# A change to a kernel

A Trainium2 kernel in raw Bass for eight cores. Each change is traced through the code before it is run; then its result is given, and at the end why.

## The inputs

From the reference program:

~~~python
D_MODEL = 1024
BATCH = 2
SEQ = 8192
DEPTH = 2
CHUNK = 64
N_MIXERS = 2
CONV_WIDTH = 3
N_HEADS = 16
HEAD_DIM = D_MODEL // N_HEADS
LEFT_CHUNKS = 8
BAND = (LEFT_CHUNKS + 1) * CHUNK
MAX_REL_DIST = 256
N_REL = 2 * MAX_REL_DIST + 1
D_FF = (((8 * D_MODEL + 2) // 3 + 255) // 256) * 256
N_CONV_LAYERS = (DEPTH + N_MIXERS - 1) // N_MIXERS
N_ATTN_LAYERS = DEPTH // N_MIXERS
N_ADA = 6
RMS_EPS = 1e-6
NEG_INF = -1e30
def setup_inputs(seed: int = 0) -> dict:
    key = jax.random.key(seed)
    ks = jax.random.split(key, 14)
    f32 = jnp.float32
    sd = D_MODEL ** -0.5
    x = jax.random.normal(ks[0], (BATCH, SEQ, D_MODEL), f32)
    c = jax.random.normal(ks[1], (BATCH, D_MODEL), f32)
    ada_w = jax.random.normal(ks[2], (DEPTH, D_MODEL, N_ADA * D_MODEL), f32) * (0.5 * sd)
    ada_b = jax.random.normal(ks[3], (DEPTH, N_ADA * D_MODEL), f32) * 0.02
    norm_gains = 1.0 + 0.02 * jax.random.normal(ks[4], (DEPTH, 4, D_MODEL), f32)
    conv_w_in = jax.random.normal(ks[5], (N_CONV_LAYERS, D_MODEL, 3 * D_MODEL), f32) * sd
    conv_w = jax.random.normal(ks[6], (N_CONV_LAYERS, CONV_WIDTH, D_MODEL), f32) * (CONV_WIDTH ** -0.5)
    conv_w_out = jax.random.normal(ks[7], (N_CONV_LAYERS, D_MODEL, D_MODEL), f32) * sd
    attn_w_qkv = jax.random.normal(ks[8], (N_ATTN_LAYERS, D_MODEL, 3 * D_MODEL), f32) * sd
    attn_rel_bias = jax.random.normal(ks[9], (N_ATTN_LAYERS, N_HEADS, N_REL), f32) * 0.1
    attn_w_out = jax.random.normal(ks[10], (N_ATTN_LAYERS, D_MODEL, D_MODEL), f32) * sd
    ffn_w_gate_up = jax.random.normal(ks[11], (DEPTH, D_MODEL, 2 * D_FF), f32) * sd
    ffn_w_down = jax.random.normal(ks[12], (DEPTH, D_FF, D_MODEL), f32) * (D_FF ** -0.5)
    return {"x": x, "c": c, "ada_w": ada_w, "ada_b": ada_b, "norm_gains": norm_gains,
            "conv_w_in": conv_w_in, "conv_w": conv_w, "conv_w_out": conv_w_out,
            "attn_w_qkv": attn_w_qkv, "attn_rel_bias": attn_rel_bias, "attn_w_out": attn_w_out,
            "ffn_w_gate_up": ffn_w_gate_up, "ffn_w_down": ffn_w_down}
~~~

## The kernel

This version passes the check below. Parts that the changes do not touch are left out, as marked.

~~~python
import ml_dtypes
import numpy as np
import concourse.bass as bass
import concourse.mybir as mybir
from concourse import bacc
from concourse.bass_utils import run_bass_kernel_spmd
F32 = mybir.dt.float32
BF16 = mybir.dt.bfloat16
AF = mybir.ActivationFunctionType
ALU = mybir.AluOpType
D = 1024
KC = 8
NT = 512
NB = 4
DFF = 2816
JC = 22
NH = 16
TOK_CORE = 2048
HALO = 512
EPS = 1e-6
NEG = -30000.0
N_TILES = 5
N_TOK = N_TILES * NT
# ... lines 24 to 29 stand in the diff
KINDS = ("conv", "ffn0", "attn", "ffn1")
ADA = [("ada", L, v, half) for L in range(2) for v in range(6) for half in range(2)]
FIRST = [("cin", fc) for fc in range(KC)] + [("cout", n) for n in range(2)]
FIRST += [("gu", 0, jp) for jp in range(JC // 2)] + [("down", 0, n, gi) for n in range(2) for gi in range(3)]
SECOND = [(x, n) for x in "kvq" for n in range(2)] + [("aout", n) for n in range(2)]
SECOND += [("gu", 1, jp) for jp in range(JC // 2)] + [("down", 1, n, gi) for n in range(2) for gi in range(3)]
UNITS = ADA + FIRST + SECOND
UNIT_AT = {name: i for i, name in enumerate(UNITS)}
SECOND_AT = {name: i for i, name in enumerate(SECOND)}
def shape_of(name):
    if name[0] == "down":
        return DOWN[name[3]][1], 512
    return KC, 384 if name[0] == "cin" else 512
def down_of(n, chunk, L):
    return ("down", L, n, chunk // 8)
def norm_items(st, blocks=range(NB)):
    return [[("sq", st, b)] for b in blocks], [[("xn", st, b)] for b in blocks]
def conv_items(t):
# ... lines 48 to 50 left out
    more = {fc: [] for fc in range(KC)}
    for b in range(NB):
        more[1 + b].append(("sq", nxt, b))
        more[2 + b].append(("xn", nxt, b))
    if t == 0:
        for half in range(2):
            more[2 + half].append(("ada", 0, 2, half))
    elif t <= 3:
        L, sub = ((0, 1), (1, 0), (1, 1))[t - 1]
        for i in range(6):
            more[i].append(("ada", L, 3 * sub + i // 2, i % 2))
    for fc in range(KC):
        o += [("cin", t, fc)] + more[fc]
    for b in range(NB):
        o += [("tr", nxt, b), ("m2", st, 0, b, 0, KC), ("m2", st, 1, b, 0, KC), ("post", st, b)]
    return o
def ffn0_items(t):
# ... lines 68 to 70 left out
    for j in range(JC):
        o += [("g", st, j), ("u", st, j)]
        if j >= 3 and (j - 3) % 4 == 0 and (j - 3) // 4 < NB:
            o.append(("sq", nxt, (j - 3) // 4))
        if j >= 5 and (j - 5) % 4 == 0 and (j - 5) // 4 < NB:
            o.append(("xn", nxt, (j - 5) // 4))
    for b in range(NB):
        o += [("tr", nxt, b), ("m2", st, 0, b, 0, JC), ("m2", st, 1, b, 0, JC), ("post", st, b)]
    return o
def ffn1_items(t):
    st = ("ffn1", t)
    first = []
    for j in range(JC):
        first += [("g", st, j), ("u", st, j)]
    second = []
    for n in range(2):
        for b in range(NB):
            second += [("m2", st, n, b, 0, 11), ("m2", st, n, b, 11, JC)]
            if n and b:
                second.append(("post", st, b - 1))
    return first, second + [("post", st, NB - 1)]
def heads_items(t, beside):
# ... lines 93 to 99 stand in the diff
            o.append(("T", t, i - 2))
        if 3 <= i < n + 3:
            o.append(("pv", t, i - 3))
            if (i - 3) % 8 == 7:
                o.append(("norm", t, (i - 3) // 8))
        if i >= 4 and (i - 4) % 8 == 7:
            o.append(("tc", t, (i - 4) // 8))
    return o
def kvq_items(t, which):
    o = []
    for x in which:
        if x == "v":
            o += [("v", t, b, n) for n in range(2) for b in range(NB)]
        else:
            o += [(x, t, fc) for fc in range(KC)]
    return o
def attn_items():
    o = kvq_items(0, "kv")
    o[8:8] = [(x, ("attn", 1), b) for b in range(NB) for x in ("sq", "xn")]
    o += [("tr", ("attn", 1), i) for i in range(4)]
    o += kvq_items(1, "kqv")
    for t in range(1, N_TILES):
# ... lines 122 to 124 left out
        if t + 1 < N_TILES:
            nxt = ("attn", t + 1)
            prenorm = [(x, nxt, b) for b in range(NB) for x in ("sq", "xn")]
# ... lines 128 to 132 left out
        for b in range(NB):
            o += [("m2", st, 0, b, 0, KC), ("m2", st, 1, b, 0, KC), ("post", st, b)]
        after = kvq_items(t + 1, "kqv") if t + 1 < N_TILES else []
        for i in range(max(len(after), len(tail))):
            o += after[i:i + 1] + tail[i:i + 1]
        o += [("tr", ff, i) for i in range(4)]
    first, second = ffn1_items(N_TILES - 1)
    return o + first + second
def order():
    st = ("conv", 0)
    o = [("sq", st, 0), ("sq", st, 1), ("xn", st, 0), ("sq", st, 2), ("xn", st, 1), ("sq", st, 3), ("xn", st, 2), ("xn", st, 3)]
    o += [("ada", 0, v, half) for v in range(2) for half in range(2)]
    o += [("pre",)] + [("tr", st, i) for i in range(4)]
    for t in range(N_TILES):
        o += conv_items(t)
# ... lines 148 to 153 stand in the diff
def units_of(item):
    kind = item[0]
    if kind == "ada":
        return [item]
    if kind == "cin":
        return [("cin", item[2])]
    if kind in ("g", "u"):
        return [("gu", LAYER_SUB[item[1][0]][0], item[2] // 2)]
    if kind in ("k", "q"):
        return [(kind, item[2] // 4)]
    if kind == "v":
        return [("v", item[3])]
    if kind == "m2":
        _, st, n, b, c0, c1 = item
# ... lines 168 to 171 left out
        return [("down", LAYER_SUB[st[0]][0], n, gi) for gi, (j0, nj) in enumerate(DOWN) if j0 < c1 and j0 + nj > c0]
# ... lines 173 to 175 left out
class Loads:
    def __init__(self):
        self.key = []
        self.first, self.last, self.slot, self.before = {}, {}, {}, {}
        for i, item in enumerate(ORDER):
            for name in units_of(item):
                key = (name, tile_of(item)) if name in SECOND_AT else (name, None)
                if key not in self.first:
                    self.first[key] = i
                    self.key.append(key)
# ... lines 186 to 188 left out
        for key in self.key:
# ... lines 190 to 206 left out
class Blocks:
    def __init__(self):
        self.key = []
        self.slot, self.before, self.free = {}, {}, {}
        for i, item in enumerate(ORDER):
            if item[0] == "sq" and item[1][0] != "ffn1":
                key = ("pre",) + item[1:]
                self.free[key] = AT[("xn",) + item[1:]]
            elif item[0] == "post":
                key = item
                self.free[key] = i
                if item[1][0] == "attn":
                    self.free[key] = AT[("xn", ("ffn1", item[1][1]), item[2])]
# ... lines 220 to 225 left out
            self.key.append(key)
# ... lines 227 to 231 left out
class Count:
    def __init__(self, name, sem, step, known):
        self.name, self.sem, self.step, self.known = name, sem, step, known
        self.value = 0
        self.after = {}
    def add(self, event):
        self.value += self.step
        self.after[event] = self.value
        return self.step
    def at(self, event):
        return 1 if self.known is None else self.known[self.name][event]
class Waits:
    def __init__(self, engine):
        self.engine = engine
        self.passed = {}
    def wait_ge(self, count, event):
        value = count.at(event)
        if self.passed.get(count.name, 0) < value:
            self.passed[count.name] = value
            self.engine.wait_ge(count.sem, value)
class Banks:
    def __init__(self):
        self.owner = [[] for _ in range(8)]
        self.bank = {}
        self.turn = {}
    def take(self, key, pool):
        i = self.turn.get(pool, 0)
        self.turn[pool] = (i + 1) % len(pool)
        bank = pool[i]
        self.bank[key] = bank
        before, self.owner[bank] = self.owner[bank], [key]
# ... lines 263 to 275 stand in the diff
        self.nc = bacc.Bacc("TRN2", target_bir_lowering=False)
        self.counts = {}
        self.banks = Banks()
        self.declare()
        self.signals()
    def count(self, name, step=1):
        c = Count(name, self.nc.alloc_semaphore(name), step, self.known)
        self.counts[name] = c
        return c
    def dram_in(self, name, shape, dt=F32):
        return self.nc.dram_tensor(name, list(shape), dt, kind="ExternalInput").ap()
    def dram(self, name, shape, dt=F32):
        return self.nc.dram_tensor(name, list(shape), dt, kind="Internal").ap()
    def sb(self, name, shape, dt, at=None):
        size = int(np.prod(shape[1:])) * (4 if dt == F32 else 2)
        if at is None:
            at, self.top = self.top, self.top + -(-size // 32) * 32
            assert self.top <= 229344, (name, self.top)
        return self.nc.alloc_sbuf_tensor_at(name, list(shape), dt, offset=at)
    def declare(self):
# ... lines 296 to 304 left out
        self.bias_t = self.dram_in("bias_t", [NH, 128, 640])
# ... lines 306 to 310 left out
        self.x2 = self.dram("x2", [N_TOK, D])
        self.x3 = self.dram("x3", [N_TOK, D])
        self.wbf = self.dram("wbf", [len(SECOND), 128, KC * 512], BF16)
        self.nbias = self.dram("nbias", [NH, 128, 640])
        self.grow = self.dram("grow", [4, D])
        sb = self.sb
        self.top = 16512
        w0 = self.top
        self.slots = [sb("slot%d" % i, [128, 4096 if i < 15 else 3072], BF16) for i in range(17)]
        at = w0 + 11 * 8192
        self.KT = sb("KT", [128, KC, 2, NT], BF16, at=at)
        self.V = sb("V", [128, 2, NB, D], BF16, at=at + 16384)
        self.QT = sb("QT", [128, KC, NT], BF16, at=at + 32768)
# ... lines 324 to 335 stand in the diff
        self.u = [sb("u%d" % i, [128, 514], F32, at=a0 + 10240 + 2080 * i) for i in range(2)]
        self.brow = sb("brow", [128, 512], F32, at=a0 + 14400)
        self.gnrow = sb("gnrow", [128, 512], F32, at=a0 + 16448)
        self.nb = sb("nb", [128, 640], F32, at=a0 + 18496)
        self.hT = sb("hT", [128, KC, NT], BF16)
        self.xn = sb("xn", [128, NB, D], BF16)
        self.x = sb("x", [128, NX, D], F32)
        self.junk = sb("junk", [128, 512], BF16)
        self.tres = sb("tres", [128, 2, 512], F32)
        self.th = sb("th", [128, 2, 512], F32)
        self.G0 = sb("G0", [128, D], F32)
        self.AB = sb("AB", [128, 2, 2, 2, KC], F32)
        self.col = sb("col", [128, 4], F32)
# ... lines 349 to 355 left out
        self.one = sb("one", [128, 8], F32)
# ... lines 357 to 360 left out
        self.vpre = sb("vpre", [128, 2], F32)
        self.hpre = sb("hpre", [128, KC, 2], BF16)
        self.ones2 = sb("ones2", [128, 128], BF16)
        self.mrow = sb("mrow", [128, 512], BF16)
        self.ps = nc.alloc_psum_tensor("ps", [128, 8, 512], F32)
    def signals(self):
        c = self.count
        self.consts = c("consts", 16)
        self.xpre_in = c("xpre_in", 16)
        self.x_in = [c("x_in%d" % s, 16) for s in range(NX)]
        self.x_out = [c("x_out%d" % s, 16) for s in range(NX)]
        self.w_cast = [c("w_cast%d" % s, 16) for s in range(17)]
        self.w_load = [c("w_load%d" % s, 16) for s in range(RING)]
# ... lines 374 to 380 stand in the diff
        self.G_in = [c("G_in%d" % i, 16) for i in range(2)]
        self.mm = c("mm")
        self.c_tanh = c("c_tanh")
        self.sq_done = c("sq_done")
        self.xn_done = c("xn_done")
        self.hT_done = c("hT_done")
        self.row_copied = c("row_copied")
        self.v_copied = c("v_copied")
        self.t1_done = c("t1_done")
        self.vpre_done = c("vpre_done")
        self.h_sq = c("h_sq")
        self.tanh_done = c("tanh_done")
        self.kq_done = c("kq_done")
# ... lines 394 to 408 left out
        self.z_done = c("z_done")
        self.PT_done = c("PT_done")
        self.sum_inv = c("sum_inv")
        self.norm_done = c("norm_done")
        self.set_done = c("set_done")
        self.ms_done = c("ms_done")
        self.rstd_done = c("rstd_done")
        self.hrstd_done = c("hrstd_done")
        self.nb_done = c("nb_done")
    def st(self, c0, n=1):
        return self.stats[:, c0:c0 + n]
    def pre_col(self, st, b):
        return 8 * KINDS.index(st[0]) + b
    def post_col(self, st, b):
# ... lines 423 to 431 stand in the diff
    def key_of(self, name, item):
        return (name, tile_of(item)) if name in SECOND_AT else (name, None)
    def drained(self, key):
        kind = key[0]
        if kind == "tr":
            return [(self.hT_done, (key[1], 2 * key[2] + 1))]
        if kind == "pre":
            return [(self.hpre_done, KC - 1)]
        if kind == "ada":
            return [(self.gate_done, key)] if key[2] % 3 == 2 else [(self.row_copied, key)]
        if kind == "turn":
            return [(self.col_done if key[1][2] % 3 else self.ab_done, key[1])]
        if kind == "c":
            return [((self.act_done, ("conv", key[1], key[2])), (self.u_done, (key[1], key[2])), (self.v_copied, (key[1], key[2])))[key[3]]]
        if kind == "cp":
            return [(self.carry_done, ("pre", key[1]))]
        if kind == "m2":
            return [(self.tres_done, key[1:])]
        if kind == "g":
            return [(self.s_done, key[1:])]
        if kind == "u":
            return [(self.act_done, key[1:])]
        if kind in ("k", "q"):
            return [(self.kq_done, key)]
# ... lines 456 to 462 stand in the diff
            return [(self.ctx_done, key[1:])]
        return [(self.norm_done, key[1:])]
    def pe_program(self):
        e, w = self.nc.tensor, Waits(self.nc.tensor)
        ps, mm, banks = self.ps, self.mm, self.banks
        def after(keys):
            for key in keys:
                for count, event in self.drained(key):
                    w.wait_ge(count, event)
        def bank_of(key, pool):
            bank, before = banks.take(key, pool)
            after(before)
# ... lines 475 to 483 left out
        def ada(item, main):
# ... lines 485 to 487 left out
            W = unit(item, item)
            bank = bank_of(item, main)
            for kc in range(KC):
                ins = e.matmul(ps[0:1, bank, :], lhsT=self.c_bf[:, kc:kc + 1], rhs=W[:, kc, :], start=(kc == 0), stop=(kc == KC - 1))
            ins.then_inc(mm.sem, mm.add(item))
# ... lines 493 to 497 left out
            for c in range(4):
                ins = e.matmul(ps[:, bank, c:c + 1], lhsT=self.brow[0:1, c * 128:(c + 1) * 128], rhs=self.one[0:1, 0:1], start=True, stop=True)
            ins.then_inc(mm.sem, mm.add(("turn", item)))
        def pre(item):
            w.wait_ge(self.xn_done, "pre")
            bank = bank_of(item, TURN0)
            for kc in range(KC):
                ins = e.transpose(out=self.psb(bank)[:, kc * 128:(kc + 1) * 128], in_=self.act[:, kc // 4, kc % 4 * 128:kc % 4 * 128 + 128],
                                  identity=self.ident[:])
            ins.then_inc(mm.sem, mm.add(item))
        def tr(item, turn):
            _, st, i = item
            w.wait_ge(self.xn_done, (st, NB - 1))
            bank = bank_of(item, turn)
            for kk in range(2):
                kc = 2 * i + kk
                for b in range(NB):
                    ins = e.transpose(out=self.psb(bank)[:, kk * 512 + b * 128:kk * 512 + (b + 1) * 128], in_=self.xn[:, b, kc * 128:(kc + 1) * 128],
                                      identity=self.ident[:])
            ins.then_inc(mm.sem, mm.add(item))
        def hT_mm(key, W, c0, main):
            bank = bank_of(key, main)
            for kc in range(KC):
                ins = e.matmul(ps[:, bank, :], lhsT=W[:, kc, c0:c0 + 128], rhs=self.hT[:, kc, :], start=(kc == 0), stop=(kc == KC - 1))
            ins.then_inc(mm.sem, mm.add(key))
        def cin(item, main):
            _, t, fc = item
            w.wait_ge(self.hT_done, (("conv", t), KC - 1))
            W = unit(("cin", fc), item)
            for g in (2, 1, 0):
                hT_mm(("c", t, fc, g), W, g * 128, main)
            if t == 0:
                w.wait_ge(self.hpre_done, KC - 1)
                bank = bank_of(("cp", fc), main)
                for i, g in enumerate((1, 2)):
                    for kc in range(KC):
                        ins = e.matmul(ps[:, bank, 2 * i:2 * i + 2], lhsT=W[:, kc, g * 128:(g + 1) * 128], rhs=self.hpre[:, kc, :],
                                       start=(kc == 0), stop=(kc == KC - 1))
                ins.then_inc(mm.sem, mm.add(("cp", fc)))
        def m2(item, main):
            _, st, n, b, c0, c1 = item
            last = KC if st[0] in ("conv", "attn") else JC
            key = ("m2", st, n, b)
            bank = bank_of(key, main) if c0 == 0 else banks.bank[key]
            for name in units_of(item):
                W = unit(name, item)
                j0, nj = DOWN[name[3]] if name[0] == "down" else (0, KC)
                for j in range(max(c0, j0), min(c1, j0 + nj)):
# ... lines 546 to 552 left out
                    ins = e.matmul(ps[:, bank, :], lhsT=lhsT, rhs=W[:, j - j0, :], start=(j == 0), stop=(j == last - 1))
            ins.then_inc(mm.sem, mm.add(key if c1 == last else item))
        def gu(item, main):
            kind, st, j = item
            w.wait_ge(self.hT_done, (st, KC - 1))
            W = unit(("gu", LAYER_SUB[st[0]][0], j // 2), item)
            hT_mm(item, W, (j % 2) * 128 + (256 if kind == "u" else 0), main)
        def kq(item, main):
            kind, t, fc = item
            w.wait_ge(self.hT_done, (("attn", t), KC - 1))
            W = unit((kind, fc // 4), item)
            hT_mm(item, W, (fc % 4) * 128, main)
        def v(item, main):
            _, t, b, n = item
            w.wait_ge(self.hT_done, (("attn", t), KC - 1))
            W = unit(("v", n), item)
            bank = bank_of(item, main)
            for kc in range(KC):
# ... lines 571 to 591 stand in the diff
        def turn_p(item):
            _, t, i = item
            w.wait_ge(self.exp_done, (t, i))
            bank = bank_of(item, TURN1)
            for j in range(5):
                ins = e.transpose(out=self.psb(bank)[:, j * 128:(j + 1) * 128], in_=self.P[:, i % 3, j * 128:(j + 1) * 128], identity=self.ident[:])
# ... lines 598 to 604 stand in the diff
                w.wait_ge(self.v_done, (t, NB - 1, 1))
            w.wait_ge(self.PT_done, (t, i))
            c0 = (2 * qb + h % 2) * 64
            for j in range(5):
                kb = qb + j
                rhs = self.V[:, (t - 1) % 2 if kb < NB else t % 2, kb % NB, h * 64:(h + 1) * 64]
                ins = e.matmul(ps[:, PV1[0], c0:c0 + 64], lhsT=self.PT[:, i % 2, j * 128:(j + 1) * 128], rhs=rhs, start=(j == 0), stop=(j == 4))
            ins.then_inc(mm.sem, mm.add(item))
        def turn_ctx(item):
            _, t, hp = item
            w.wait_ge(self.norm_done, (t, hp))
            bank = bank_of(item, TURN1)
            for qb in range(NB):
                ins = e.transpose(out=self.psb(bank)[:, qb * 128:(qb + 1) * 128], in_=self.pair[:, hp % 2, qb * 128:(qb + 1) * 128], identity=self.ident[:])
            ins.then_inc(mm.sem, mm.add(item))
        w.wait_ge(self.consts, "all")
        second = False
        for item in ORDER:
            kind = item[0]
            second = second or kind == "k"
            main, turn = (MAIN1, TURN1) if second else (MAIN0, TURN0)
# ... lines 626 to 641 left out
            elif kind == "S":
                scores(item)
# ... lines 644 to 649 left out
    def act_program(self):
        e, w = self.nc.scalar, Waits(self.nc.scalar)
        ps, mm, bank = self.ps, self.mm, self.banks.bank
        def sq(item):
# ... lines 654 to 662 left out
            e.activation(out=self.xn[:, b, :], in_=self.x[:, s, :], func=AF.Square, scale=1.0 / 32, accum_out=self.st(self.pre_col(st, b))).then_inc(
                self.sq_done.sem, self.sq_done.add((st, b)))
        def xn(item):
            _, st, b = item
            w.wait_ge(self.rstd_done, (st, b))
            e.activation(out=self.xn[:, b, :], in_=self.x[:, BLOCKS.of("pre", st, b), :], func=AF.Copy, scale=self.st(self.pre_col(st, b) + 4)).then_inc(
                self.xn_done.sem, self.xn_done.add((st, b)))
        def pre():
            w.wait_ge(self.xpre_in, "x")
            e.activation(out=self.act[:, 0:2, :], in_=self.tres[:], func=AF.Square, scale=1.0 / 32, accum_out=self.st(152)).then_inc(
                self.sq_done.sem, self.sq_done.add("pre"))
            w.wait_ge(self.rstd_done, "pre")
            e.activation(out=self.act[:, 0:2, :], in_=self.tres[:], func=AF.Copy, scale=self.st(153)).then_inc(
                self.xn_done.sem, self.xn_done.add("pre"))
        def tr(item):
# ... lines 678 to 685 left out
            for kk in range(2):
                kc = 2 * i + kk
                e.activation(out=self.hT[:, kc, :], in_=self.psb(bank[item])[:, kk * 512:(kk + 1) * 512], func=AF.Identity,
                             scale=self.AB[:, L, sub, 0, kc:kc + 1], bias=self.AB[:, L, sub, 1, kc:kc + 1]).then_inc(
                    self.hT_done.sem, self.hT_done.add((st, kc)))
        def ada(item):
# ... lines 692 to 696 left out
            e.copy(out=self.brow[0:1, :], in_=ps[0:1, bank[item], :]).then_inc(self.row_copied.sem, self.row_copied.add(item))
        def cin(item):
# ... lines 699 to 702 left out
            e.copy(out=self.vcopy[:], in_=ps[:, bank[("c", t, fc, 2)], :]).then_inc(self.v_copied.sem, self.v_copied.add((t, fc)))
            if t == 0:
# ... lines 705 to 707 left out
                e.copy(out=self.vpre[:], in_=ps[:, bank[("cp", fc)], 2:4]).then_inc(self.vpre_done.sem, self.vpre_done.add(fc))
# ... lines 709 to 711 left out
            e.activation(out=self.th[:, 0, :], in_=self.u[fc % 2][:, 2:514], func=AF.Copy, scale=self.cw[:, fc, 2:3]).then_inc(
                self.t1_done.sem, self.t1_done.add((t, fc)))
        def m2(item):
            _, st, n, b, c0, c1 = item
            if c1 != (KC if st[0] in ("conv", "attn") else JC):
# ... lines 717 to 722 left out
            e.activation(out=self.junk[:], in_=ps[:, bank[key], :], func=AF.Square, scale=1.0 / 32,
                         accum_out=self.st(self.post_col(st, b) + 4 * n)).then_inc(self.h_sq.sem, self.h_sq.add(key[1:]))
        def gate(item):
            _, st, j = item
            w.wait_ge(mm, item)
            if j >= 2:
                w.wait_ge(self.act_done, (st, j - 2))
            elif st[1] > (0 if st[0] == "ffn0" else 1):
                w.wait_ge(self.act_done, ((st[0], st[1] - 1), JC - 2 + j))
            e.activation(out=self.th[:, j % 2, :], in_=ps[:, bank[item], :], func=AF.Tanh, scale=0.5).then_inc(
                self.tanh_done.sem, self.tanh_done.add((st, j)))
        def kq(item):
            kind, t, fc = item
            w.wait_ge(mm, item)
            if kind == "k":
                ins = e.copy(out=self.KT[:, fc, t % 2, :], in_=ps[:, bank[item], :])
# ... lines 739 to 747 stand in the diff
            e.activation(out=self.P[:, i % 3, :], in_=self.z[:, i % 2, :], func=AF.Exp, bias=self.st(96 + i % 3), scale=-1.0,
                         accum_out=self.st(104 + 8 * (h // 2 % 2) + 2 * qb + h % 2)).then_inc(self.exp_done.sem, self.exp_done.add((t, i)))
        def ctx(item):
            _, t, hp = item
            w.wait_ge(mm, item)
            e.copy(out=self.ctxT[:, hp, :], in_=self.psb(bank[item])[:, 0:512]).then_inc(self.ctx_done.sem, self.ctx_done.add((t, hp)))
        junk = [None]
        tr_before, hT_before, row_before = {}, {}, {}
        turned, taken, row = None, None, None
        for item in ORDER:
            if item[0] == "sq" and item[2] == 0 and turned:
                tr_before[item[1]] = turned
            if item[0] == "tr":
# ... lines 761 to 772 left out
        e.activation(out=self.c_th[:], in_=self.c_sb[:], func=AF.Tanh, scale=0.5).then_inc(self.c_tanh.sem, self.c_tanh.add("c"))
        for item in ORDER:
# ... lines 775 to 777 left out
            elif kind == "xn":
                xn(item)
            elif kind == "pre":
                pre()
            elif kind == "tr":
                tr(item)
            elif kind == "ada":
                ada(item)
            elif kind == "cin":
                cin(item)
            elif kind == "m2":
                m2(item)
            elif kind == "g":
                gate(item)
# ... lines 792 to 798 stand in the diff
        e, w = self.nc.vector, Waits(self.nc.vector)
        ps, mm, bank = self.ps, self.mm, self.banks.bank
        def pre(item):
            w.wait_ge(mm, item)
            w.wait_ge(self.ab_done, ("ada", 0, 0, 1))
            w.wait_ge(self.ab_done, ("ada", 0, 1, 1))
            for kc in range(KC):
                e.tensor_scalar(out=self.hpre[:, kc, :], in0=self.psb(bank[item])[:, kc * 128:kc * 128 + 2], scalar1=self.AB[:, 0, 0, 0, kc:kc + 1],
                                scalar2=self.AB[:, 0, 0, 1, kc:kc + 1], op0=ALU.mult, op1=ALU.add).then_inc(self.hpre_done.sem, self.hpre_done.add(kc))
        def ada(item):
            _, L, v, half = item
            sub = v // 3
            if v % 3 == 2:
# ... lines 812 to 814 left out
                e.tensor_tensor(out=self.brow[0:1, :], in0=ps[0:1, bank[item], :], in1=self.brow[0:1, :], op=ALU.add).then_inc(
# ... lines 816 to 821 left out
            src = ps[:, bank[("turn", item)], 0:4]
# ... lines 823 to 834 left out
        def cin(item):
            _, t, fc = item
            u = self.u[fc % 2]
            if t == 0:
                w.wait_ge(self.vpre_done, fc)
                e.scalar_tensor_tensor(out=self.carry[:, fc, :], in0=ps[:, bank[("cp", fc)], 0:2], scalar=self.cmask_sb[:, 0:1],
# ... lines 841 to 857 left out
            e.tensor_tensor(out=u[:, 2:514], in0=ps[:, bank[("c", t, fc, 1)], :], in1=self.vcopy[:], op=ALU.mult).then_inc(
# ... lines 859 to 870 left out
            if t and fc == 0:
                w.wait_ge(mm, ("m2", ("conv", t - 1), 1, NB - 1))
            e.tensor_tensor(out=self.act[:, fc, :], in0=ps[:, bank[("c", t, fc, 0)], :], in1=t1, op=ALU.mult).then_inc(
                self.act_done.sem, self.act_done.add(("conv", t, fc)))
        def up(item):
# ... lines 876 to 878 left out
            e.scalar_tensor_tensor(out=th, in0=th, scalar=1.0, in1=ps[:, bank[("g", st, j)], :], op0=ALU.add, op1=ALU.mult).then_inc(
# ... lines 880 to 885 left out
            e.scalar_tensor_tensor(out=self.act[:, j, :], in0=th, scalar=0.5, in1=ps[:, bank[item], :], op0=ALU.mult, op1=ALU.mult).then_inc(
# ... lines 887 to 891 left out
        def part(st, n, b):
            if st[0] == "ffn1":
                return self.tres[:, b % 2, :] if n else self.tres0[:, b, :]
            return self.tres[:, n, :]
        def m2(item):
            _, st, n, b, c0, c1 = item
            if c1 != (KC if st[0] in ("conv", "attn") else JC):
# ... lines 899 to 908 left out
            e.tensor_tensor(out=part(st, n, b), in0=ps[:, bank[key], :], in1=gate_rows(st)[:, n * 512:(n + 1) * 512], op=ALU.mult).then_inc(
                self.tres_done.sem, self.tres_done.add((st, n, b)))
        def post(item):
            _, st, b = item
            c, s = self.post_col(st, b), BLOCKS.of("post", st, b)
            w.wait_ge(self.hrstd_done, (st, b, 1))
            w.wait_ge(self.tres_done, (st, 1, b))
            w.wait_ge(self.x_in[s], item)
            for n in range(2):
                half = self.x[:, s, n * 512:(n + 1) * 512]
                e.scalar_tensor_tensor(out=half, in0=part(st, n, b), scalar=self.st(c + 12), in1=half, op0=ALU.mult, op1=ALU.add).then_inc(
                    self.x_new.sem, self.x_new.add((st, b, n)))
            posted[0] = (st, b)
        def v(item):
# ... lines 923 to 937 stand in the diff
            w.wait_ge(mm, item)
            if i >= 2:
                w.wait_ge(mm, ("pv", t, i - 2))
            e.tensor_copy(out=self.PT[:, i % 2, :], in_=self.psb(bank[item])[:, 0:640]).then_inc(self.PT_done.sem, self.PT_done.add((t, i)))
        def norm(item):
            _, t, hp = item
            c = 104 + 8 * (hp % 2)
            w.wait_ge(self.exp_done, (t, 8 * hp + 7))
            e.reciprocal(out=self.st(c + 16, 8), in_=self.st(c, 8)).then_inc(self.sum_inv.sem, self.sum_inv.add((t, hp)))
            w.wait_ge(self.sum_inv, (t, hp))
            w.wait_ge(mm, ("pv", t, 8 * hp + 7))
            if hp >= 2:
                w.wait_ge(mm, ("tc", t, hp - 2))
            e.tensor_tensor(out=self.pair[:, hp % 2, :].rearrange("p (h d) -> p h d", d=64), in0=ps[:, PV1[0], :].rearrange("p (h d) -> p h d", d=64),
# ... lines 952 to 956 left out
        for item in ORDER:
# ... lines 958 to 969 left out
        for item in ORDER:
            kind = item[0]
            if kind == "pre":
                pre(item)
            elif kind == "ada":
                ada(item)
            elif kind == "cin":
                cin(item)
            elif kind == "u":
                up(item)
            elif kind == "m2":
                m2(item)
            elif kind == "post":
                post(item)
# ... lines 984 to 990 stand in the diff
                norm(item)
    def freed(self, w, key):
        before = LOADS.before[key]
        if before is None:
            return
        item = ORDER[LOADS.last[before]]
        if item[0] == "cin":
            item = ("cp", item[2]) if item[1] == 0 else ("c", item[1], item[2], 0)
        elif item[0] == "m2" and item[5] == (KC if item[1][0] in ("conv", "attn") else JC):
            item = item[:4]
        w.wait_ge(self.mm, item)
    def pool_program(self):
# ... lines 1003 to 1038 left out
        e.memset(self.one[:], 1.0).then_inc(self.set_done.sem, self.set_done.add("one"))
        e.memset(self.half[:], -0.5).then_inc(self.set_done.sem, self.set_done.add("half"))
        e.memset(self.tres[:], 0.0).then_inc(self.set_done.sem, self.set_done.add("tres"))
        e.memset(self.ones2[:], 1.0).then_inc(self.set_done.sem, self.set_done.add("ones2"))
        w.wait_ge(self.set_done, "half")
        work = []
        for n, key in enumerate(LOADS.key):
            if key[1] is None:
                before = LOADS.before[key]
                work.append((LOADS.last[before] if before else -1, 4, n, cast, key))
        for h in range(NH):
            work.append((AT[("cin", 1 + h // 4, 2 * (h % 4) + 1)], 3, h, negate, h))
        for i in range(len(SECOND)):
            work.append((AT[("g", ("ffn0", i // 6), 3 + 3 * (i % 6))], 3, i, second, i))
        for n, item in enumerate(ORDER):
            if item[0] == "sq":
                work.append((n, 1, n, rstd, item))
            elif item[0] == "pre":
                work.append((n, 1, n, rstd_pre, item))
            elif item[0] == "post":
                work.append((n, 2, n, rstd_post, item))
        for _, _, _, run, key in sorted(work, key=lambda x: x[:3]):
            run(key)
    def sp_program(self):
# ... lines 1063 to 1070 left out
        def rows_of(kind, st, b):
            r = st[1] * NT + b * 128
# ... lines 1073 to 1078 left out
            return self.x3[r:r + 128, :], self.out[r - NT:r - NT + 128, :]
# ... lines 1080 to 1090 left out
                made = ("post", (SOURCE[st[0]], st[1]), b)
                w.wait_ge(self.x_out[BLOCKS.slot[made]], made)
            e.dma_start(out=self.x[:, s, :], in_=rows_of(*key)[0]).then_inc(self.x_in[s].sem, self.x_in[s].add(key))
        def store_x(key):
            _, st, b = key
            s = BLOCKS.slot[key]
            w.wait_ge(self.x_new, (st, b, 1))
            e.dma_start(out=rows_of(*key)[1], in_=self.x[:, s, :]).then_inc(self.x_out[s].sem, self.x_out[s].add(key))
        def load_nb(h):
            if h:
                w.wait_ge(self.nb_out, h - 1)
            e.dma_start(out=self.nb[:], in_=self.bias_t[h]).then_inc(self.nb_in.sem, self.nb_in.add(h))
        def store_nb(h):
# ... lines 1104 to 1116 stand in the diff
            c0 = v * D + half * 512
            before = AT_ADA[item]
            if before:
                if before[2] % 3 == 2:
                    w.wait_ge(self.grow_out, before)
                else:
                    w.wait_ge(self.mm, ("turn", before))
            e.dma_start(out=self.brow[0:1, :], in_=self.ada_b[L:L + 1, c0:c0 + 512]).then_inc(self.brow_in.sem, self.brow_in.add(item))
            e.dma_start(out=self.gnrow[0:1, :], in_=self.gains[L, 2 * (v // 3) + 1:2 * (v // 3) + 2, half * 512:half * 512 + 512]).then_inc(
                self.gnrow_in.sem, self.gnrow_in.add(item))
        def rows_out(item):
            _, L, v, half = item
            w.wait_ge(self.gate_done, item + ("out",))
            g = 2 * L + v // 3
            e.dma_start(out=self.grow[g:g + 1, half * 512:half * 512 + 512], in_=self.brow[0:1, :]).then_inc(self.grow_out.sem, self.grow_out.add(item))
        def load_G(kind):
            g = KINDS.index(kind)
            w.wait_ge(self.grow_out, ("ada", g // 2, 3 * (g % 2) + 2, 1))
            if kind == "ffn0":
                w.wait_ge(self.tres_done, (("conv", N_TILES - 1), 1, NB - 1))
            elif kind == "attn":
                w.wait_ge(self.tres_done, (("ffn0", N_TILES - 1), 1, NB - 1))
            elif kind == "ffn1":
                w.wait_ge(self.mm, ("m2", ("ffn0", N_TILES - 1), 1, NB - 1))
# ... lines 1141 to 1144 left out
        before = None
        for item in ORDER:
# ... lines 1147 to 1149 left out
        for out, src in ((self.c_sb[:], self.cvec), (self.ident[:], self.idbf), (self.cmask_sb[:], self.cmask), (self.cw[:], self.conv_wT),
                         (self.bT[:], self.ada_bT), (self.gT[:], self.gainsT), (self.mrow[0:1, :], self.hmask[0:1, :]),
                         (self.mrow[64:65, :], self.hmask[1:2, :])):
# ... lines 1153 to 1157 left out
        for n, key in enumerate(LOADS.key):
            if key[1] is not None:
                work.append((LOADS.last[LOADS.before[key]], 3, n, load_w, (key,)))
        for n, key in enumerate(BLOCKS.key):
            before = BLOCKS.before[key]
            i = BLOCKS.free[before] + 3 if before else -1
            if key[1][0] in SOURCE:
                i = max(i, AT[("post", (SOURCE[key[1][0]], key[1][1]), key[2])] + 4)
            work.append((i, 2, n, load_x, (key,)))
            if key[0] == "post":
                work.append((AT[key], 1, n, store_x, (key,)))
        for h in range(NH):
            i = AT[("cin", 1 + h // 4, 2 * (h % 4))]
# ... lines 1171 to 1177 stand in the diff
                work.append((AT[AT_ADA[item]], 6, n, rows_in, (item,)))
                work.append((AT[item], 6, n, rows_out, (item,)))
        work.append((AT[("ada", 0, 2, 1)], 7, 0, load_G, ("conv",)))
        work.append((AT[("m2", ("conv", N_TILES - 1), 1, NB - 1, 0, KC)], 7, 0, load_G, ("ffn0",)))
        work.append((AT[("m2", ("ffn0", N_TILES - 1), 1, NB - 1, 0, JC)], 7, 0, load_G, ("attn",)))
        work.append((AT[("m2", ("ffn0", N_TILES - 1), 1, NB - 1, 0, JC)], 7, 1, load_G, ("ffn1",)))
        for _, _, _, run, args in sorted(work, key=lambda x: x[:3]):
            run(*args)
        for s in range(NX):
            last = [key for key in BLOCKS.key if key[0] == "post" and BLOCKS.slot[key] == s][-1]
            w.wait_ge(self.x_out[s], last)
    def build(self):
        with self.nc.Block() as block:
# ... lines 1191 to 1216 left out
def _weight_units(ada_w, conv_w_in, conv_w_out, attn_w_qkv, attn_w_out, ffn_w_gate_up, ffn_w_down):
# ... lines 1218 to 1222 left out
    for name in UNITS:
        kind = name[0]
        if kind == "ada":
            c0 = name[2] * D + name[3] * 512
            put(name, ada_w[name[1]][:, c0:c0 + 512])
# ... lines 1228 to 1239 left out
        else:
            c0 = "qkv".index(kind) * D + name[1] * 512
            put(name, attn_w_qkv[0][:, c0:c0 + 512])
# ... lines 1243 to 1269 left out
def _rows(xb, lo, hi):
    out = np.zeros((hi - lo, xb.shape[1]), dtype=np.float32)
    a = max(lo, 0)
    if hi > a:
        out[a - lo:] = xb[a:hi]
    return out
def kernel(x, c, ada_w, ada_b, norm_gains, conv_w_in, conv_w, conv_w_out, attn_w_qkv, attn_rel_bias, attn_w_out,
# ... lines 1277 to 1284 left out
    for k in range(n_cores):
# ... lines 1286 to 1288 left out
        in_maps.append(m)
# ... lines 1290 to 1295 left out
~~~

## The check

Each version is built for the chip and then run in the instruction-level simulator with its race detector on. The run must end, and the outputs must be finite and agree with the reference within bounds. A version can fail by a data race, a semaphore race, a deadlock, NaN or inf, wrong values, a read of memory that it has not written, or a refusal by the build. The simulator fills memory that was never written with NaN and refuses most reads of bytes that still belong to an earlier tile.

## Change 1, to the kernel above

~~~diff
--- before.py
+++ after.py
@@ -24,6 +24,7 @@
 N_OUT = (N_TILES - 1) * NT
 NX = 5
 RING = 6
+NBIAS = 4
 DOWN = ((0, 8), (8, 8), (16, 6))
 LAYER_SUB = {"conv": (0, 0), "ffn0": (0, 1), "attn": (1, 0), "ffn1": (1, 1)}
 SOURCE = {"ffn0": "conv", "attn": "ffn0", "ffn1": "attn"}
@@ -93,7 +94,7 @@
     o = []
     n = 64
     for i in range(n + 5):
-        if i < n:
+        if i < n and i % 2 == 0:
             o.append(("S", t, i))
         o += beside[len(beside) * i // n:len(beside) * (i + 1) // n]
         if 2 <= i < n + 2:
@@ -148,6 +149,10 @@
     for t in range(N_TILES):
         o += ffn0_items(t)
     return o + attn_items()
+def step_of(i):
+    return 2 * (i // 8) + i % 2, i % 8 // 2
+def last_step(h):
+    return 8 * (h // 2) + 6 + h % 2
 ORDER = order()
 AT = {item: i for i, item in enumerate(ORDER)}
 assert len(AT) == len(ORDER)
@@ -263,13 +268,14 @@
         return bank, before
     def take_scores(self, key):
         _, t, i = key
-        bank = MAIN1[0] if t == 1 and i % 2 else 0
+        bank = MAIN1[0] if t == 1 and i % 4 else 0
+        before = [k for b in range(bank, bank + 3) for k in self.owner[b]]
+        for b in range(bank, bank + 3):
+            self.owner[b] = [key]
         self.bank[key] = bank
-        before = [k for b in (bank, bank + 1) for k in self.owner[b]]
-        self.owner[bank] = self.owner[bank + 1] = [key]
         return before
 TURN0, MAIN0 = (0, 1), (2, 3, 4, 5, 6, 7)
-TURN1, PV1, MAIN1 = (2,), (3,), (4, 5, 6, 7)
+TURN1, PV1, MAIN1 = (3,), (4,), (5, 6, 7)
 class Program:
     def __init__(self, known):
         self.known = known
@@ -324,12 +330,13 @@
         self.G1 = sb("G1", [128, D], F32, at=at + 40960)
         at = w0 + 6 * 8192
         self.ctxT = sb("ctxT", [128, KC, NT], BF16, at=at)
-        self.bias = sb("bias", [128, 3, 640], F32, at=at + 8192)
-        self.P = sb("P", [128, 3, 640], BF16, at=at + 8192 + 7680)
-        self.PT = sb("PT", [128, 2, 640], BF16, at=at + 8192 + 7680 + 3840)
-        self.z = sb("z", [128, 2, 640], F32, at=at + 8192 + 7680 + 3840 + 2560)
-        self.pair = sb("pair", [128, 2, 512], BF16, at=at + 8192 + 7680 + 3840 + 2560 + 5120)
-        self.tres0 = sb("tres0", [128, NB, 512], F32, at=at + 8192 + 7680 + 3840 + 2560 + 5120 + 2048)
+        self.bias = sb("bias", [128, NBIAS, 640], F32, at=at + 8192)
+        at += 8192 + NBIAS * 2560
+        self.P = sb("P", [128, 3, 640], BF16, at=at)
+        self.PT = sb("PT", [128, 2, 640], BF16, at=at + 3840)
+        self.z = sb("z", [128, 2, 640], F32, at=at + 3840 + 2560)
+        self.pair = sb("pair", [128, 2, 512], BF16, at=at + 3840 + 2560 + 5120)
+        self.tres0 = sb("tres0", [128, NB, 512], F32, at=at + 3840 + 2560 + 5120 + 2048)
         a0 = self.top
         self.act = sb("act", [128, JC, NT], BF16)
         self.vcopy = sb("vcopy", [128, 512], F32, at=a0 + 8192)
@@ -374,7 +381,7 @@
         self.w_bf = [c("w_bf%d" % i, 16) for i in range(len(SECOND))]
         self.nb_in = c("nb_in", 16)
         self.nb_out = c("nb_out", 16)
-        self.bias_in = [c("bias_in%d" % i, 16) for i in range(3)]
+        self.bias_in = [c("bias_in%d" % i, 16) for i in range(NBIAS)]
         self.brow_in = c("brow_in", 16)
         self.gnrow_in = c("gnrow_in", 16)
         self.grow_out = c("grow_out", 16)
@@ -423,9 +430,9 @@
         return 32 + 16 * KINDS.index(st[0]) + b
     def psb(self, bank):
         return self.ps[:, bank, :].bitcast(BF16)
-    def scores(self, key):
-        bank = self.banks.bank[key]
-        return self.ps[:, bank:bank + 2, :].rearrange("p a b -> p (a b)")[:, 0:640]
+    def scores(self, t, i):
+        bank = self.banks.bank[("S", t, i - i % 2)]
+        return self.ps[:, bank:bank + 3, :].rearrange("p a b -> p (a b)")[:, i % 2 * 640:i % 2 * 640 + 640]
     def weights(self, name, s):
         nk, width = shape_of(name)
         return self.slots[s][:, 0:nk * width].rearrange("p (k c) -> p k c", c=width)
@@ -456,7 +463,7 @@
         if kind == "v":
             return [(self.v_done, key[1:])]
         if kind == "S":
-            return [(self.z_done, key[1:])]
+            return [(self.z_done, (key[1], key[2] + 1))]
         if kind == "T":
             return [(self.PT_done, key[1:])]
         if kind == "tc":
@@ -571,21 +578,24 @@
                 ins = e.matmul(ps[:, bank, :], lhsT=self.hT[:, kc, b * 128:(b + 1) * 128], rhs=W[:, kc, :], start=(kc == 0), stop=(kc == KC - 1))
             ins.then_inc(mm.sem, mm.add(item))
         def scores(item):
-            _, t, i = item
-            h, qb = i // 4, i % 4
-            fc, r0, q0 = h // 2, (h % 2) * 64, qb * 128
+            _, t, i0 = item
             after(banks.take_scores(item))
-            out = self.scores(item)
-            if i == 0:
+            if i0 == 0:
                 w.wait_ge(self.kq_done, ("q", t, KC - 1))
-            qT = self.QT[r0:r0 + 64, fc, q0:q0 + 128]
-            edges = sorted({0, NT - q0, 512, 640})
-            for lo, hi in zip(edges[:-1], edges[1:]):
+            parts = []
+            for i in (i0, i0 + 1):
+                h, qb = step_of(i)
+                q0 = qb * 128
+                edges = sorted({0, NT - q0, 384 if h % 2 else 512, 512 if q0 == 0 else 640, 640})
+                parts += [(lo, h, q0, hi) for lo, hi in zip(edges[:-1], edges[1:])]
+            for lo, h, q0, hi in sorted(parts):
+                fc, r0 = h // 2, (h % 2) * 64
+                out = self.scores(t, i0 + h % 2)
                 old = lo < NT - q0
                 k0 = q0 + lo if old else lo - (NT - q0)
                 rhs = self.KT[r0:r0 + 64, fc, (t - 1) % 2 if old else t % 2, k0:k0 + hi - lo]
                 masked = old and t == 1
-                ins = e.matmul(out[:, lo:hi], lhsT=qT, rhs=rhs, start=True, stop=not masked)
+                ins = e.matmul(out[:, lo:hi], lhsT=self.QT[r0:r0 + 64, fc, q0:q0 + 128], rhs=rhs, start=True, stop=not masked)
                 if masked:
                     ins = e.matmul(out[:, lo:hi], lhsT=self.ones2[r0:r0 + 1, :], rhs=self.mrow[r0:r0 + 1, 0:hi - lo], start=False, stop=True)
             ins.then_inc(mm.sem, mm.add(item))
@@ -598,7 +608,7 @@
             ins.then_inc(mm.sem, mm.add(item))
         def values(item):
             _, t, i = item
-            h, qb = i // 4, i % 4
+            h, qb = step_of(i)
             if i % 8 == 0:
                 bank_of(("pv", t, i // 8), PV1)
             if i == 0:
@@ -739,9 +749,8 @@
             else:
                 ins = e.activation(out=self.QT[:, fc, :], in_=ps[:, bank[item], :], func=AF.Copy, scale=-0.125)
             ins.then_inc(self.kq_done.sem, self.kq_done.add(item))
-        def exp(item):
-            _, t, i = item
-            h, qb = i // 4, i % 4
+        def exp(t, i):
+            h, qb = step_of(i)
             if i >= 3:
                 w.wait_ge(mm, ("T", t, i - 3))
             w.wait_ge(self.z_done, (t, i))
@@ -792,7 +801,8 @@
             elif kind in ("k", "q"):
                 kq(item)
             elif kind == "S":
-                exp(item)
+                exp(item[1], item[2])
+                exp(item[1], item[2] + 1)
             elif kind == "tc":
                 ctx(item)
     def dve_program(self):
@@ -923,15 +933,16 @@
             _, t, b, n = item
             w.wait_ge(mm, item)
             e.tensor_copy(out=self.V[:, t % 2, b, n * 512:(n + 1) * 512], in_=ps[:, bank[item], :]).then_inc(self.v_done.sem, self.v_done.add((t, b, n)))
-        def top(item):
-            _, t, i = item
-            w.wait_ge(mm, item)
-            w.wait_ge(self.bias_in[(t * NH + i // 4) % 3], (t, i // 4))
+        def top(t, i):
+            h, qb = step_of(i)
+            s = (t * NH + h) % NBIAS
+            w.wait_ge(mm, ("S", t, i - i % 2))
+            w.wait_ge(self.bias_in[s], (t, h))
             if i >= 2:
                 w.wait_ge(self.exp_done, (t, i - 2))
             elif t > 1:
                 w.wait_ge(self.exp_done, (t - 1, 62 + i))
-            e.tensor_tensor_reduce(out=self.z[:, i % 2, :], in0=self.scores(item), in1=self.bias[:, (t * NH + i // 4) % 3, :], scale=1.0, scalar=3.0e38,
+            e.tensor_tensor_reduce(out=self.z[:, i % 2, :], in0=self.scores(t, i), in1=self.bias[:, s, :], scale=1.0, scalar=3.0e38,
                                    op0=ALU.add, op1=ALU.min, accum_out=self.st(96 + i % 3)).then_inc(self.z_done.sem, self.z_done.add((t, i)))
         def copy_pT(item):
             _, t, i = item
@@ -984,7 +995,8 @@
             elif kind == "v":
                 v(item)
             elif kind == "S":
-                top(item)
+                top(item[1], item[2])
+                top(item[1], item[2] + 1)
             elif kind == "T":
                 copy_pT(item)
             elif kind == "norm":
@@ -1104,13 +1116,13 @@
             w.wait_ge(self.nb_done, h)
             e.dma_start(out=self.nbias[h], in_=self.nb[:]).then_inc(self.nb_out.sem, self.nb_out.add(h))
         def load_bias(t, h):
-            if (t, h) < (1, 3):
+            if (t, h) < (1, NBIAS):
                 w.wait_ge(self.mm, ("u", ("ffn0", N_TILES - 1), JC - 1))
                 w.wait_ge(self.nb_out, NH - 1)
             else:
-                before = (t, h - 3) if h >= 3 else (t - 1, NH - 3 + h)
-                w.wait_ge(self.z_done, (before[0], 4 * before[1] + 3))
-            s = (t * NH + h) % 3
+                before = (t, h - NBIAS) if h >= NBIAS else (t - 1, NH - NBIAS + h)
+                w.wait_ge(self.z_done, (before[0], last_step(before[1])))
+            s = (t * NH + h) % NBIAS
             e.dma_start(out=self.bias[:, s, :], in_=self.nbias[h]).then_inc(self.bias_in[s].sem, self.bias_in[s].add((t, h)))
         def rows_in(item):
             _, L, v, half = item
@@ -1171,7 +1183,10 @@
             work.append((i, 4, h, load_nb, (h,)))
             work.append((AT[("cin", 1 + h // 4, 2 * (h % 4) + 1)] + 1, 4, h, store_nb, (h,)))
             for t in range(1, N_TILES):
-                i = AT[("S", t, 4 * h - 9)] if h >= 3 else AT[("S", t - 1, 55 + 4 * h)] if t > 1 else AT[("k", 0, 0)]
+                if h >= NBIAS:
+                    i = AT[("S", t, last_step(h - NBIAS) // 2 * 2)]
+                else:
+                    i = AT[("S", t - 1, last_step(NH - NBIAS + h) // 2 * 2)] if t > 1 else AT[("k", 0, 0)]
                 work.append((i, 5, NH * t + h, load_bias, (t, h)))
         for n, item in enumerate(AT_ADA):
             if item[2] % 3 == 2:
~~~

### Trace

1. The diff in order.
   - `NBIAS = 4` is new.
   - `heads_items` emits `S` only at even `i`.
   - `step_of` and `last_step` map steps to heads.
   - `take_scores` takes three banks; TURN1, PV1 and MAIN1 become (3), (4), (5,6,7).
   - The SBUF block from `P` to `tres0` moves, and `bias_in` grows to four semaphores.
   - `scores(t, i)` views three banks; `drained` for S names step `i+1`.
   - PE scores interleave two heads; `values`, `exp` and `top` use `step_of`.
   - ACT and DVE run two steps per S.
   - `load_bias` and its place in the SP list are rewritten.

2. Step map. i=0..7 gives (h,qb) = (0,0),(1,0),(0,1),(1,1),(0,2),(1,2),(0,3),(1,3); i=35 gives (9,1); i=63 gives (15,3). Each group of eight is still one head pair, so `norm` with `8 * hp + 7`, `pv` with `i // 8`, and columns `2*qb + h%2` keep their meaning. `last_step(9)` = 32+6+1 = 39, which is (9,3). This holds.

3. Matmul regions. An even head occupies columns 0..639 (bank 0, then 128 columns of bank 1); an odd head occupies 640..1279 (384 columns of bank 1, 256 of bank 2). Does a piece cross a bank? Cuts at 512 (even) and 384 (odd) fall on 512 and 1024. Old and new keys split at `NT - q0`, which is in the edge set. The extra `512 if q0 == 0` repeats `NT - q0`. No piece crosses.

4. Row tiles. Heads use rows 0..63 and 64..127, and the Trainium skill's PSUM page says different row tiles may not write one bank at once. Bank 1 is shared. Sorted order, as (lo, head, bank):
   - q0=0: (0,e,0) (0,o,1) (384,o,2) (512,e,1) (512,o,2).
   - q0=128: (0,e,0) (0,o,1) (384,e,0) (384,o,2) (512,e,1).
   - q0=256: (0,e,0) (0,o,1) (256,e,0) (256,o,1) (384,o,2) (512,e,1).
   - q0=384: the same with 128 for 256.

   In each, an odd-row matmul into bank 2 stands between the last odd write of bank 1 and the even write. It shares the odd head's rows, so it streams after that write. The TensorE page states that matmuls start and end in program order, so the even write cannot start before it. The sort keeps the two apart. Masked t=1 pieces follow their own main matmul in the same rows and bank, so no other `start` clears their bits in between.

5. Bank ownership. S sets all three owners to its key, and the next taker waits `z_done` of `key[2] + 1`, the second DVE read. For t=1, i=0,2,4 use banks 0, 5, 0; i=4 waits z_done(1,1). For t>1, i=2 waits z_done(t,1). PV on 4 and turns on 3 are disjoint from 0..2. MAIN1 has three banks: g0,u0,g1 take 5,6,7 and u1 waits g0's `s_done`, produced by DVE at the earlier `u0`. No bank is reclaimed early.

6. Does the earlier S deadlock? `exp(i0+1)` waits `T(i0-2)`, which ORDER places after the beside slice of iteration i0. ACT sits there before doing that slice, while PE must pass the slice to reach T. A main item in the slice waits for the owner three takes back. The visible beside candidates, 44 g/u items, eight prenorm items and about 20 m2/post items, over 64 iterations, give at most two items a slice. Owners therefore lie before S, where ACT and DVE have already been. A slice holding g21, u21 and an m2 needing them would take three items. The assembly of `beside` is left out, but no printed line gives a slice that long.

7. Remaining waits in a middle trip. S4: top4 needs exp2 and top5 needs exp3; exp3 needs T0, which precedes S4 on PE. exp5 needs T2, which needs exp2 and copy_pT1, both before S4 on their queues. If the bank-3 owner is a `tc`, its ACT copy comes in an odd iteration before the even S. `copy_pT2` needs pv0, before S4. The cycle does not form.

8. Reuse of z, P and stats. z[i%2] waits exp_done(i-2), and the min column i%3 is older still. Across tiles, column 96 is read by exp(t-1,63) and rewritten by top(t,0), which names only step 62; `norm(t-1,7)` on DVE waits step 63 first. P slots at t+1 follow S on PE, after T(t,63). Sum columns of pair hp+2 follow S(8hp+16), whose tops stand after norm(hp) on DVE. All are ordered.

9. SBUF bytes from slot 6: 8192+10240+3840+2560+5120+2048+8192 = 40192, under 5*8192 = 40960 where KT starts. The fourth bias buffer reaches 18432, so it now enters slot 8. Might a down weight there still be read, since the load names only `u` JC-1? Slot choice is left out, but SP earlier runs `load_G("ffn1")`, which waits mm for the last ffn0 `m2`, at an index below AT[("k",0,0)]. That closes it whichever weight sits there.

10. Bias loads. s = h%4. h=4 at t=1 waits z_done(1,6), and h=5 waits step 7; both are listed at S(1,6). Their readers start at step 16. At t=2, h=0 waits z_done(1,54) and h=3 waits z_done(1,63), listed at S 54 and 62; all keys are even, so they exist in AT. Each slot has its own semaphore and one load in flight. An SP wait for `z_done` of step 8hp+7, listed at S(8hp+6), needs, of the exponentials, exp(8hp+5). Load offsets of +3 cannot jump from before S(8hp+4) past S(8hp+6), since at least four T/pv items stand between.

11. Operands. DVE reads one PSUM tensor spanning two banks, as in the earlier 640-wide view; the bias is in SBUF. Legal.

12. No fault follows from printed lines. The riskiest new access is the even head's write to bank 1 beside the odd head's, closed by `sorted(parts)` putting an odd bank-2 matmul between. The remaining doubt is the unseen beside slice and the strictness of the row-tile test. The forecast is a pass.

Verdict before the run: it passes the check (chance of passing: 77 in 100).

### Result

The version failed with a data race.

~~~text
PsumBankConflict: PSUM bank conflict (core 0): PE WRITE(ps) and the earlier PE WRITE(ps) both use PSUM bank 1, partitions 0-31, and nothing orders them: the earlier instruction is PE instruction #5019 and engine PE is only synchronized with PE instructions through #4992. PSUM collision: two Tensor Engine matmuls from different row tiles (stationary operands at SBUF partitions 64 and 0, tiling mode 64x128) write the same PSUM bank quadrant (partitions 0-127 and 0-127) without ordering. The PE array runs different row tiles of one tiling mode concurrently; on trn2 this is NRT error 1004 (PSUM_COLLISION) at 4 or more fp32 columns per matmul and silently wrong sums at 1-2 columns.
Prior Instruction I-5746 :  PE Matmult out=[dt.float32@ps_set+640:[[4096, 128], [1, 384]]] in=[dt.bfloat16@KT_66_set+524288:[[8192, 64], [1, 384]], dt.bfloat16@QT_68_set+262144:[[4096, 64], [1, 128]]] start_tensor_calc=True stop_tensor_calc=False tile_size=(64, 128) tile_position=(64, 0) 
Current Instruction I-5750 :  PE Matmult out=[dt.float32@ps_set+512:[[4096, 128], [1, 128]]] in=[dt.bfloat16@KT_66_set+512:[[8192, 64], [1, 128]], dt.bfloat16@QT_68_set:[[4096, 64], [1, 128]]] start_tensor_calc=True stop_tensor_calc=True tile_size=(64, 128) tile_position=(0, 0) 
~~~

## Trying a fix

The message names PE writes to bank 1 in `scores`. The earlier one (`ps_set+640`, 384 columns, stationary rows from 64) is the odd head's first piece; the current one (`ps_set+512`, 128 columns, rows from 0) is the even head's tail. PE is synchronized only through #4992, before #5019. The change put two 640-column heads into three banks, so they share the middle one. `sorted(parts)` supplies only issue order. Step 4 relied on it and on an intervening odd bank-2 matmul, which supplies no synchronization. One repair is a completion wait between the last odd write ending at 384 and the even write starting at 512. Four score banks would instead leave two main banks. No other printed matmuls share a bank across these rows within one `S`; successive owners wait for `z_done`.

~~~diff
--- before.py
+++ after.py
@@ -592,4 +592,6 @@
                 fc, r0 = h // 2, (h % 2) * 64
                 out = self.scores(t, i0 + h % 2)
+                if h % 2 == 0 and lo == 512:
+                    w.wait_ge(mm, ("shared", t, i0))
                 old = lo < NT - q0
                 k0 = q0 + lo if old else lo - (NT - q0)
@@ -599,4 +601,6 @@
                 if masked:
                     ins = e.matmul(out[:, lo:hi], lhsT=self.ones2[r0:r0 + 1, :], rhs=self.mrow[r0:r0 + 1, 0:hi - lo], start=False, stop=True)
+                if h % 2 and hi == 384:
+                    ins.then_inc(mm.sem, mm.add(("shared", t, i0)))
             ins.then_inc(mm.sem, mm.add(item))
         def turn_p(item):
~~~

Every odd head has exactly one piece ending at 384, and it sorts before the even piece at 512. Its increment, placed after any mask matmul, lets PE wait for all odd writes to the shared bank. The final `S` increment stays on a later matmul. The count grows by 128 with distinct events and no new semaphore. The wait needs only earlier PE work. The remaining risk is a bank-order deadlock in the unseen beside slices; a pass is likelier. Chance of passing: 77 in 100.

The patched version deadlocked.

~~~text
DeadlockException: Deadlock detected!
simulate(): machine quiescent with 39 timeline(s) still parked — deadlock:
  core 0 I-15083: parked on SemWait { wait: SyncWait { sync_type: semaphore, id: 171, ant_name: Some("mm"), wait_mode: sem_ge_imm, wait_value: Some(738), wait_reg: None }, receive_overhead_ns: 4 }
  core 0 I-18428: parked on SemWait { wait: SyncWait { sync_type: semaphore, id: 171, ant_name: Some("mm"), wait_mode: sem_ge_imm, wait_value: Some(738), wait_reg: None }, receive_overhead_ns: 7 }
  core 0 I-18429: parked on DeviceAcquire { device: Engine { engine: DVE, component: WAIT_STAGE }, role: OTHER, parts: DeviceParts { mask: 65535, mode: 0 } }
  core 0 I-18431: parked on DeviceAcquire { device: Engine { engine: DVE, component: WAIT_STAGE }, role: OTHER, parts: DeviceParts { mask: 65535, mode: 0 } }
[cut]
~~~

### A second try, on top of the first

The bank fault no longer shows; the hidden deadlock does. The excerpt is cut, but shows two waits for `mm` 738, one followed by queued DVE work. Counting gives 557 before t=1's heads, then 178 through `T(1,56)`. Three `tr` items, likely in `beside` after eight prenorm items, make 738; twelve items put the third at iteration 58. PE's `T(1,56)` takes bank 3 from that `tr` and waits for its `hT_done`. ACT reaches that `tr` only after `exp(1,59)`, which waits for `T(1,56)`. DVE waits in `copy_pT`. Change 1's paired ACT call set this off; step 6 considered only main-bank owners. Odd `exp` must return behind the even slice. A fourth `P` buffer would exceed the space before `KT` by 512 bytes, so an ACT-only `E` item serves.

~~~diff
--- before.py
+++ after.py
@@ -95,6 +95,6 @@
     n = 64
     for i in range(n + 5):
-        if i < n and i % 2 == 0:
-            o.append(("S", t, i))
+        if i < n:
+            o.append(("E" if i % 2 else "S", t, i))
         o += beside[len(beside) * i // n:len(beside) * (i + 1) // n]
         if 2 <= i < n + 2:
@@ -807,5 +807,6 @@
             elif kind == "S":
                 exp(item[1], item[2])
-                exp(item[1], item[2] + 1)
+            elif kind == "E":
+                exp(item[1], item[2])
             elif kind == "tc":
                 ctx(item)
~~~

ACT now handles the iteration-58 `tr` before `exp(1,59)`, so PE can reclaim bank 3. Odd exponentials regain their earlier place, while PE scores and DVE tops stay paired. Each `top` still needs only an exponential placed before its `S`. No memory or `mm` increment is added. The new item depends on unseen dispatch code ignoring it, and tiles after t=1 remain untested with three main banks; both look moderate risks. Chance of passing: 87 in 100.

The patched version passed the check.

The passing run confirms that the patched version's wait and `E` item remove both faults; it was not run on a chip. That three `tr` items stand in `beside` was a guess at left-out lines, and the patch rests on left-out dispatch code ignoring `E`. "Odd `exp` must return behind the even slice" is too strong, since the same text names a fourth `P` buffer. Given up are the bank-1 writes' overlap and ACT's paired call.

## Why change 1 failed

The rule comes from the PSUM page of the Trainium skill: different row tiles may not write one PSUM bank at once, and software must synchronize them. Before the change one `S` held one head, on one row tile, and the next `S` on those banks waited for `z_done`. On a chip, by that page, a real overlap raises error 1004 or gives wrong sums; whether the matmul between the two writers avoids overlap in time is not run.

The second fault has its own rule, about in-order queues. An engine that stops at a wait cannot reach its later items. If the awaited instruction itself needs one of those later items, directly or through a bank that the item drains, neither engine moves. Before the change each odd `exp` stood at its own `S`, after the even iteration's slice and after the `T` three steps back, so ACT had drained what stood in between.

The trace in hindsight. Step 4 found the right bank, the right row tiles and the failing order "(0,o,1) (384,o,2) (512,e,1)", then closed it with "The sort keeps the two apart". It took the TensorE page's program-order start and end of matmuls as separation between row tiles. The same page says row tiles compute concurrently, with starts about 4 ns apart. Once the matmuls begin, the printed loop has no `wait_ge`, so nothing waits for the odd write to complete. The cases q0=128, 256 and 384 have the same unsynchronized pair on bank 1. Step 12 named this access as the riskiest and closed it with the same sort.

Step 6 asked the right question, whether the early `exp(i0+1)` can block what PE must pass, but tested only main items and the number of items in a slice. One item is enough if it holds the turn bank: a `tr` drained by ACT in the slice and a `T` that takes the bank next. Step 7 followed the bank-3 owner only for a `T` or a `tc` and said "The cycle does not form"; the second run shows that one does. That the item was a `tr` rests on left-out lines and on the count that fits.

To carry over. When matmuls of different row tiles of one tiling mode (here stationary partitions 0 and 64) are made to write one PSUM bank on the same partitions, look for a semaphore wait on the first writer's completion, or an explicit drain, before the second; issue order or a matmul placed between them does not count. When a wait is moved earlier on one engine, check each item it now stands before, turn-bank items included, for something that the awaited instruction needs.
